# A change to a kernel

A Trainium2 kernel in Tile. Each change is traced through the code before it is run; then its result is given, and at the end why.

## The inputs

From the reference program:

~~~python
D_MODEL = 1024
BATCH = 1
SEQ = 256
DEPTH = 1
CTX_LEN = 256
GRID_W = 64
A_HEADS = 4
A_DK = 128
A_DV = 128
A_KW = A_HEADS * A_DK
A_VW = A_HEADS * A_DV
A_CHUNK = 64
B_WIDTH = 512
HYENA_ORDER = 2
HYENA_SHORT = 3
HYENA_EMB = 33
HYENA_BANDS = (HYENA_EMB - 1) // 2
HYENA_FFN = 64
HYENA_FAST_DECAY = 0.3
HYENA_SLOW_DECAY = 1.5
HYENA_TARGET = 1e-2
HYENA_SHIFT = 0.05
HYENA_L1_EPS = 1e-6
D_FF = 2816
N_MOD = 9
RMS_EPS = 1e-6
COL_V = 0
COL_FFW = COL_V + A_VW
COL_FBW = COL_FFW + A_KW
COL_Q = COL_FBW + A_KW
COL_G = COL_Q + A_KW
COL_HY = COL_G + A_VW
COL_MERGE = COL_HY + 3 * B_WIDTH
IN_COLS = COL_MERGE + 2 * D_MODEL
DEPTH_2 = 2
CHUNK = 64
SSD_HEAD_DIM = 64
SSD_WIDTH = D_MODEL // 2
SSD_HEADS = SSD_WIDTH // SSD_HEAD_DIM
SSD_GROUPS = 2
SSD_HPG = SSD_HEADS // SSD_GROUPS
SSD_STATE = 64
SSD_CONV = 4
SSD_XBC = SSD_WIDTH + 2 * SSD_GROUPS * SSD_STATE
RWKV_HEAD_DIM = 64
RWKV_WIDTH = D_MODEL // 4
RWKV_HEADS = RWKV_WIDTH // RWKV_HEAD_DIM
RWKV_DECAY_RANK = 32
def setup_inputs(seed=0):
    out = dict(first_inputs(seed))
    for name, value in second_inputs(seed + 1).items():
        if name != "x":
            out[name + "_2"] = value
    return out
def setup_inputs(seed=0):
    import zlib
    import numpy as np
    out = dict(_drawn_inputs(seed))
    spreads = {}
    factors = {'ctx': 5.38,
     'c_ctx': 4.169,
     'hgrn_lb_logits': 8.0,
     'hyena_conv_b': 4.546,
     'hyena_freq1': 3.112,
     'hyena_freq2': 4.166,
     'ssd_conv_b_2': 4.879,
     'ssd_norm_g_2': 4.275,
     'rwkv_w2_2': 3.471,
     'rwkv_a0_2': 5.182,
     'rwkv_ln_g_2': 8.0,
     'rwkv_ln_b_2': 6.212,
     'gla_b_a_2': 4.635,
     'gla_norm_g_2': 8.0,
     'moe_b_rg_2': 8.0,
     'moe_b_re_2': 5.254}
    for name, (base, spread) in spreads.items():
        noise = np.random.default_rng([zlib.crc32(name.encode()), seed]).standard_normal(out[name].shape)
        drawn = base * np.exp(spread * noise) if base else spread * noise
        out[name] = jnp.asarray(drawn.astype(out[name].dtype))
    for name, factor in factors.items():
        out[name] = (out[name] * factor).astype(out[name].dtype)
    return out
~~~

## The kernel

This version passes the check below. Parts that the changes do not touch are left out, as marked.

~~~python
import math
from contextlib import ExitStack
import numpy as np
import concourse.bass as bass
import concourse.tile as tile
from concourse import mybir
import concourse._compat as _compat
def _warn_once_fixed(msg, *args, **kwargs):
    pass
_compat.warn_once_per_call_stack = _warn_once_fixed
_compat.log.warn_once_per_call_stack = _warn_once_fixed
F32 = mybir.dt.float32
F32R = mybir.dt.float32r
I32 = mybir.dt.int32
U8 = mybir.dt.uint8
AF = mybir.ActivationFunctionType
OP = mybir.AluOpType
# ... lines 18 to 20 left out
T = 256
# ... lines 22 to 34 left out
def _pos_embed():
    q = D // 4
    om = (1.0 / (np.float32(10000.0) ** (np.arange(q, dtype=np.float32) / np.float32(q)))).astype(np.float32)
    rows = T // 64
# ... lines 39 to 45 left out
def _consts():
# ... lines 47 to 51 left out
    rows = [(2 * n + u, 1.0) for u in range(2)] + [(511 - 2 * n - u, -1.0) for u in range(2)]
# ... lines 53 to 57 left out
    tt = (np.arange(T, dtype=fp) / fp(T - 1)).astype(fp)
# ... lines 59 to 78 left out
    rows = np.arange(12)[None] * 128 + p[:, None]
# ... lines 80 to 84 left out
def _layout(inp):
# ... lines 86 to 90 left out
    vecs, off = [], 0
# ... lines 92 to 178 left out
def body(tc, I, out, dump=None, stop=99):
    nc = tc.nc
    V, S, G, PE, SP = _engines(nc)
    dump = dump or (lambda name, ap: None)
    def pool(es, name, bufs=1, space=None, side=None):
        kw = dict(space=space) if space is not None else {}
        if side:
            kw["side"] = side
        return es.enter_context(tc.tile_pool(name=name, bufs=bufs, reuse_waits="tile", **kw))
    es = ExitStack()
    with es:
# ... lines 190 to 194 left out
        split = pool(one, "split", 4)
        small = pool(one, "small", 2)
        ps = pool(one, "ps", 1, PSUM)
        ones = const.tile([128, 256], F32, name="ones")
        V.memset(ones, 1.0)
        vec = const.tile([128, I["vec"].shape[1]], F32, name="vec")
        ident = const.tile([128, 128], F32, name="ident")
# ... lines 202 to 210 left out
        eps6, eps5, eps12, eps64 = (eps[:, i:i + 1] for i in range(4))
        def vcol(name, i=0):
            o, n = VEC[name]
            return vec[:, o + i:o + i + 1]
# ... lines 215 to 251 left out
        def mod_round(r):
            pm = ps.tile([128, 512], F32, name="pm", bufs=1)
# ... lines 254 to 269 left out
            pt = ps.tile([128, 4, 4, 2], F32, name="misc", bufs=1)
# ... lines 271 to 294 left out
        def rms_scale(x):
# ... lines 296 to 301 left out
            rs = small.tile([128, 256], F32, name="rs", bufs=2)
# ... lines 303 to 319 left out
        def half_ffn(work, hx, idx, mi, between=None):
            n = 256 * len(hx)
            mg = small.tile([128, 8, 2], F32, name="mg")
            for g in range(NG):
# ... lines 324 to 330 left out
                hh = work.tile([128, 2, 512], F32R, name="hh")
                hl = work.tile([128, 2, 512], F32R, name="hl")
                for f in range(2):
                    pg = ps.tile([128, 512], F32, name="pg", bufs=2)
# ... lines 335 to 344 left out
                    p = ps.tile([128, 512], F32, name="pd", bufs=2)
# ... lines 346 to 376 left out
            p = ps.tile([128, 512], F32, name="pd", bufs=2)[:64, :256]
            PE.matmul(p, w1, zt, start=True, stop=True)
            sin_of(h1, p, hv(0), hv(1), (a, n))
            p = ps.tile([128, 512], F32, name="pd", bufs=2)[:64, :256]
# ... lines 381 to 388 left out
                    p = ps.tile([128, 512], F32, name="pg", bufs=2)
# ... lines 390 to 396 left out
                pn = ps.tile([128, 512], F32, name="pd", bufs=2)
# ... lines 398 to 415 left out
        with ExitStack() as e1:
# ... lines 417 to 419 left out
            with ExitStack() as e2:
# ... lines 421 to 429 left out
                rs = [rms_scale(x) for x in (hT, hc)]
# ... lines 431 to 445 left out
        with ExitStack() as e1:
# ... lines 447 to 488 left out
                    p = ps.tile([128, 512], F32, name="pg", bufs=2)
# ... lines 490 to 494 left out
            for c in range(2, 6):
                w = w_in(c)
                dr, hs_ = divmod(c - 2, 2)
                hh = slice(2 * hs_, 2 * hs_ + 2)
# ... lines 499 to 521 left out
                pt = ps.tile([128, 4, 128], F32, name="misc", bufs=1)
# ... lines 523 to 535 left out
            st = hgp.tile([128, 2, 4, 256], F32, name="st")
            ks = hgp.tile([128, 4, 256], F32, name="qk", bufs=4)
            V.tensor_add(ks, kx[:, 0], kx[:, 1])
            for tt in range(2):
                p = ps.tile([128, 4, 128], F32, name="pu", bufs=2)
                tk = slice(128 * tt, 128 * tt + 128)
# ... lines 542 to 544 left out
            for lv in range(8):
# ... lines 546 to 559 left out
                for tt in range(2):
                    p = ps.tile([128, 4, 128], F32, name="pu", bufs=2)
                    tk = slice(128 * tt, 128 * tt + 128)
# ... lines 563 to 577 left out
                p = ps.tile([128, 256], F32, name="pd", bufs=2)
# ... lines 579 to 603 left out
            for h in range(2):
                hh = slice(2 * h, 2 * h + 2)
# ... lines 606 to 638 left out
                    pe, po = (ps.tile([128, 512], F32, name="pd", bufs=2) for _ in range(2))
# ... lines 640 to 681 left out
                    p = ps.tile([128, 256], F32, name="pg", bufs=2)
# ... lines 683 to 687 left out
            hpool = pool(es, "hpool", side="right")
            hk = hpool.tile([128, 2, 1024], F32, name="hk")
# ... lines 690 to 700 left out
            yh, yl = ahi[:, :, 256:], alo[:, :, 256:]
# ... lines 702 to 717 left out
                    p = ps.tile([128, 256], F32, name="pd", bufs=2)
# ... lines 719 to 730 left out
        with ExitStack() as e1:
# ... lines 732 to 738 left out
            cen, rs, r2, nrm = (hp.tile([128, 256], F32, name=n) for n in ("cen", "rs2", "r2", "nrm"))
            p = sum_d(sq_w, 256)
            pc = sum_d(None, 256, lambda k: hT[:, k], "pu")
            S.activation(cen, pc[:, :256], AF.Copy)
            S.activation(rs, p[:, :256], AF.Ln, bias=eps6)
            S.activation(r2, rs, AF.Exp, scale=-1.0)
            S.activation(rs, rs, AF.Exp, scale=-0.5)
# ... lines 746 to 750 left out
            S.activation(nrm, nrm, AF.Ln, bias=eps5)
            S.activation(nrm, nrm, AF.Exp, scale=-0.5)
            V.tensor_mul(nrm, nrm, rs)
        act.close()
        one.close()
        if stop <= 3:
            tail.close()
            return
        ringa = pool(es, "ringa", 3)
        lnp = pool(es, "lnp")
        pb = pool(es, "psb", 1, PSUM)
        big = lambda: pb.tile([128, 1024], F32, name="big", bufs=2)
        bank = lambda n="pg": pb.tile([128, 512], F32, name=n, bufs=2)
        cf = const.tile([128, 536], F32, name="cf")
        SP.dma_start(cf, I["cf"])
        strict, incl, blk = cf[:, :128], cf[:, 128:256], cf[:, 256:384]
        smask = cf[:, :256].rearrange("p (u t) -> p u t", u=2)
        iota, w8 = cf[:, 384:448], cf[:, 448:456]
        rowc, lim, prs = cf[:, 456:468], cf[:, 468:516], cf[:, 516:532]
        hmask = cf[:, 532:536]
        CW = -math.exp(-0.5)
        V.tensor_sub(lvl[:, 1], lvl[:, 1], lvl[:, 0])
        cm = lnp.tile([128, 2, 6, 64], U8, name="cm")
        idc = lnp.tile([128, 64], F32, name="idc")
        for b in range(2):
# ... lines 776 to 807 stand in the diff
            mx = pool(mxs, "mx")
            vc = lambda n, i=0: vcol(f"{n}{l}", i)
            fl = lambda x: x.rearrange("p a t -> p (a t)")
            yh = mx.tile([128, 8, 256], F32R, name="yh")
            yl = mx.tile([128, 8, 256], F32R, name="yl")
            misc = mx.tile([128, 256], F32, name="miscp")
            sde = ExitStack()
            ax = pool(sde, "ax")
            ah = ax.tile([128, 8, 256], F32R, name="ah")
            al = ax.tile([128, 8, 256], F32R, name="al")
            if l == 0:
                x, nrm = hT
                for k in range(8):
                    V.scalar_tensor_tensor(x[:, k], x[:, k], vcol("ln_in_g", k), nrm, op0=OP.mult, op1=OP.mult)
                    S.activation(ah[:, k], x[:, k], AF.Identity, bias=vcol("ln_in_b", k))
                    V.scalar_tensor_tensor(al[:, k], x[:, k], vcol("ln_in_b", k), ah[:, k].bitcast(F32),
                                           op0=OP.add, op1=OP.subtract)
                    G.tensor_scalar(x[:, k], x[:, k], vcol("ln_in_b", k), None, op0=OP.add)
                dump("hn", x)
                for tt in range(2):
                    for kq in range(2):
                        p = bank("pd")
                        for k in range(4):
                            PE.transpose(p[:, 128 * k:128 * k + 128], x[:, 4 * kq + k, 128 * tt:128 * tt + 128], ident)
                        S.activation(hk[:, tt, 512 * kq:512 * kq + 512], p, AF.Copy)
                rwfree()
            else:
                for kq in range(4):
                    p = bank("pd").rearrange("p (k t) -> p k t", k=2)
                    for k in range(2):
                        for tt in range(2):
                            PE.transpose(p[:, k, 128 * tt:128 * tt + 128],
                                         hk[:, tt, 128 * (2 * kq + k):128 * (2 * kq + k) + 128], ident)
# ... lines 841 to 846 left out
            def wsp(t):
                r = []
                for h in range(2):
# ... lines 850 to 853 left out
                    for e, x in ((V, slice(0, 640)), (G, slice(640, 1024))):
                        e.tensor_tensor(lo[:, x], c[:, x], hi[:, x].bitcast(F32), op=OP.subtract)
                    r.append((hi, lo))
                return lambda o, n=128: tuple(x[:, o % 1024:o % 1024 + n] for x in r[o // 1024])
            def slot(c):
                t = ringa.tile([128, 2048], F32, name="wa")
                SP.dma_start(t, I["w_in2"][l, c])
                with ExitStack() as es_:
                    for i in last if c < 2 else ():
                        es_.enter_context(tc.issue_after(i.ins))
                    return wsp(t)
            def proj(w, j):
                p = bank("pg")[:, :256]
# ... lines 867 to 869 left out
            def y_split(t, c):
                S.activation(yh[:, c], t, AF.Copy)
                V.tensor_sub(yl[:, c], t, yh[:, c].bitcast(F32))
            sd = pool(sde, "sd")
            gl = pool(sde, "gl")
            rwe = ExitStack()
            rw = pool(rwe, "rw", side="right")
# ... lines 877 to 879 left out
            wr = lnp.tile([128, 8, 36], F32, name="wr")
            S.dma_start(wr, I["w_r"][l])
            rb = lnp.tile([128, 36], F32, name="rb")
            wrg = lnp.tile([128, 8, 36], F32, name="wrg")
            def router_weights():
                p = bank("pd")
                o = VEC[f"sm{l}"][0] + 2
                PE.matmul(p[:, :36], vec[:36, o:o + 1].to_broadcast([36, 128]), ident[:36, :36], start=True, stop=False)
                for k in range(8):
# ... lines 889 to 894 stand in the diff
            gg_, er, kk, rwv = (rw.tile([128, 2, 256], F32, name=n) for n in ("gg_", "er", "kk", "rwv"))
            wag, wag2 = wg_[:, 0], wg_[:, 1]
            S.dma_start(wag2, I["wag2"][l])
            wa2 = gl.tile([16, 128], F32, name="wa2")
            S.dma_start(wa2, I["wa2"][l])
            rwp = {}
            def shift(p, i, o):
                S.activation(o, p, AF.Identity, scale=omu[:, i:i + 1])
                V.scalar_tensor_tensor(o[:, 1:], p[:, :255], vc("mu", i), o[:, 1:], op0=OP.mult, op1=OP.add)
# ... lines 904 to 906 left out
            def g_rw():
# ... lines 908 to 910 left out
                S.activation(misc, proj(w, 1), AF.Copy)
# ... lines 912 to 914 left out
                for n, i in (("k", 0), ("r", 1), ("v", 2)):
# ... lines 916 to 920 left out
                    if i == 0:
                        for a, b, o in ((0, 32, sg), (32, 64, ai), (64, 128, gg_)):
                            p = bank("pd").rearrange("p (j t) -> p j t", j=2)
                            for j in range(2):
                                PE.matmul(p[:, j], wag2[a:b, 128 * j:128 * j + 128], wag[a:b], start=True, stop=True)
                                if o is sg:
                                    S.activation(sg[:, j], p[:, j], AF.Sigmoid, bias=vc("w0", j))
                                elif o is ai:
                                    S.activation(ai[:, j], p[:, j], AF.Sigmoid, bias=vc("a0", j))
# ... lines 930 to 1040 left out
                for tt in range(2):
                    gs = kk[:, tt]
# ... lines 1043 to 1104 left out
            rows = sd.tile([128, 256], F32, name="rows")
            rt = sd.tile([128, 2, 128], F32, name="rt")
# ... lines 1107 to 1140 left out
            def g_sd():
# ... lines 1142 to 1175 left out
                for c in range(2):
                    py = bank("pg").rearrange("p (c t) -> p c t", c=2)
                    for hp_ in range(2 * c, 2 * c + 2):
# ... lines 1179 to 1189 left out
                        for h in range(2):
# ... lines 1191 to 1194 left out
                            xs = slice(64 * hd, 64 * hd + 64)
# ... lines 1196 to 1221 left out
            def g_gate():
                lg = gl.tile([128, 256], F32, name="kg")
# ... lines 1224 to 1241 left out
            def g_gl():
# ... lines 1243 to 1256 left out
                for tt in range(2):
                    p = bank("pg")[:, :256]
                    tk = slice(128 * tt, 128 * tt + 128)
# ... lines 1260 to 1270 left out
                for lv in range(-1, 8):
# ... lines 1272 to 1287 left out
                    if lv < 7:
# ... lines 1289 to 1292 left out
                        mk = lvl[:, 0, lv].unsqueeze(1).rearrange("p a (n u h) -> p a u n h", u=2, h=h)[:, :, 1]
                        for tt in range(2):
                            V.copy_predicated(up(sa)[:, :, 64 // h * tt:64 // h * (tt + 1)],
                                              mk.to_broadcast([128, 4, 64 // h, h]),
# ... lines 1297 to 1302 left out
                og = qx[:, 0:2]
                p = bank("pd").rearrange("p (j t) -> p j t", j=2)
                for hd in range(4):
                    j, h = divmod(hd, 2)
                    hs = slice(64 * h, 64 * h + 64)
                    c = slice(64 * hd, 64 * hd + 64)
# ... lines 1309 to 1311 left out
                S.activation(og, p, AF.Copy)
                sq = q8[:, 0:2]
                S.activation(sq, og, AF.Square)
                p = bank("pd")
                PE.matmul(p, blk, fl(sq), start=True, stop=True)
                S.activation(fl(sq), p, AF.Ln, scale=1.0 / 64, bias=eps6)
                S.activation(sq, sq, AF.Exp, scale=-0.5)
                V.tensor_mul(gg, gg, sq)
                for j in range(2):
                    V.scalar_tensor_tensor(og[:, j], og[:, j], vc("gnorm", j), gg[:, j], op0=OP.mult, op1=OP.mult)
                y_split(og, slice(6, 8))
                dump(f"yg{l}", og)
                yield
            gens = {"r": g_rw(), "s": g_sd(), "g": g_gl(), "d": g_dt(), "a": g_gate()}
# ... lines 1326 to 1350 stand in the diff
                    w = wsp(t)
                    p = [bank(("pg", "pd")[s % 2])[:, :256] for tt in range(2)]
                    for h, tt in ((0, 0), (0, 1), (1, 0), (1, 1)) if s < 3 else ((0, 0), (1, 0), (0, 1), (1, 1)):
                        tk = slice(128 * tt, 128 * tt + 128)
                        for k in range(4 * h, 4 * h + 4):
                            mm3(p[tt], (yh[:, k, tk], yl[:, k, tk]), w(256 * k, 256), k == 0, k == 7)
# ... lines 1357 to 1400 stand in the diff
            e4 = lambda x: x.rearrange("p a (g e) -> p a g e", g=4)
            o8 = lambda x: x.unsqueeze(3).to_broadcast([128, 2, 4, 8])
            ge, ee = lg[:, :, 32:], e4(lg[:, :, :32])
            def first_max(x, shape, w, name):
                mxv, km = (rt.tile(shape[:-1], F32, name=name + n) for n in "ml")
                key, oh = (rt.tile(shape, F32, name=name + n) for n in "ko")
                wide = lambda t: t.unsqueeze(len(shape) - 1).to_broadcast(shape)
                V.tensor_reduce(mxv, x, axis=AX.X, op=OP.max)
                V.tensor_tensor(key, x, wide(mxv), op=OP.is_equal)
                V.tensor_tensor(key, key, w, op=OP.mult)
                V.tensor_reduce(km, key, axis=AX.X, op=OP.max)
                V.tensor_tensor(oh, key, wide(km), op=OP.is_equal)
                return mxv, oh
            w48 = w8.unsqueeze(1).unsqueeze(1).to_broadcast([128, 2, 4, 8])
            m1, oh1 = first_max(ee, [128, 2, 4, 8], w48, "e1")
            gm, ohg = first_max(ge, [128, 2, 4], w8[:, 4:].unsqueeze(1).to_broadcast([128, 2, 4]), "g")
            e2 = t48("e2")
            V.scalar_tensor_tensor(e2, oh1, -1e30, ee, op0=OP.mult, op1=OP.add)
            m2, oh2 = first_max(e2, [128, 2, 4, 8], w48, "e2")
            sm = rt.tile([128, 2, 32], F32, name="sm_")
            o12 = t48("o12")
            V.tensor_add(o12, oh1, oh2)
            V.tensor_tensor(e4(sm), o12, o8(ohg), op=OP.mult)
            p = bank("pd")
            PE.matmul(p[:, :32], strict, sm[:, 0], start=True, stop=True)
            PE.matmul(p[:, 32:64], ones[:, :128], sm[:, 0], start=True, stop=False)
            PE.matmul(p[:, 32:64], strict, sm[:, 1], start=False, stop=True)
            pm = mp.tile([128, 2, 32], F32, name="pm")
            V.scalar_tensor_tensor(pm, p[:, :64].rearrange("p (a e) -> p a e", a=2), 1.0, sm, op0=OP.add, op1=OP.mult)
            gt = mp.tile([128, 2, 32], F32, name="gt")
            key = mp.tile([128, 48], F32, name="key")
            novf = mp.tile([128, 1], I32, name="novf")
            def gates():
                gx_, d4 = t4("gx"), t4("d4")
                gw, dd, g1, g2 = sc("gw"), sc("dd"), sc("g1"), sc("g2")
                V.tensor_tensor(gx_, ge, gm.unsqueeze(2).to_broadcast([128, 2, 4]), op=OP.subtract)
                S.activation(gx_, gx_, AF.Exp)
                V.tensor_sub(d4, m2, m1)
                V.tensor_mul(d4, d4, ohg)
                V.tensor_reduce(dd, d4, axis=AX.X, op=OP.add)
                S.activation(dd, dd, AF.Exp)
# ... lines 1442 to 1446 left out
                for o, w in ((oh1, g1), (oh2, g2)):
                    V.tensor_tensor(o, o, w.unsqueeze(3).to_broadcast([128, 2, 4, 8]), op=OP.mult)
                V.tensor_add(o12, oh1, oh2)
                V.tensor_tensor(e4(gt), o12, o8(ohg), op=OP.mult)
                p2 = bank("pd")
                for tt in range(2):
                    PE.matmul(p2[:, :32], ones[:, :128], sm[:, tt], start=tt == 0, stop=tt == 1)
                c16 = rt.tile([128, 16, 1], F32, name="c16")
                V.tensor_reduce(c16, p2[:, :32].rearrange("p (a e) -> p a e", e=2), axis=AX.X, op=OP.max)
                fl48 = rt.tile([128, 48], F32, name="fl48")
                V.tensor_tensor(fl48.rearrange("p (r a) -> p r a", r=3),
                                c16.rearrange("p a o -> p o a").to_broadcast([128, 3, 16]),
                                lim.rearrange("p (r a) -> p r a", r=3), op=OP.is_gt)
# ... lines 1460 to 1574 stand in the diff
                                        m16.to_broadcast([128, 2, 16]), op=OP.mult)
                        V.tensor_reduce(dst[:, tt], tp, axis=AX.X, op=OP.add)
                V.tensor_scalar(pp.rearrange("p a e o -> p (a e o)"), pp.rearrange("p a e o -> p (a e o)"), off[:, 0],
                                None, op0=OP.subtract)
# ... lines 1579 to 1585 stand in the diff
                    t = slot_tile(rings, f"d{c % 9}")
                    G.indirect_dma_start(out=t, out_offset=None, in_=moe_rows,
# ... lines 1588 to 1601 stand in the diff
            dump(f"mix{l}", hk)
            if stop <= 4 + 2 * l:
                m[0].close()
                return
            last = moe(l, *m)
            if stop <= 5 + 2 * l:
                return
TABLES = {"natural_log_exp_and_others": (AF.Ln, AF.Exp), "sigmoid_and_others": (AF.Sigmoid, AF.Tanh),
          "exp_and_others": (AF.Exp, AF.Tanh)}
def _tables(nc):
    cur = nc.cur_bb.bb.instructions
    known = {f for t in TABLES.values() for f in t}
    for block in nc.main_func.blocks:
        ins = block.instructions
        fs = [(i, x.func) for i, x in enumerate(ins)
              if getattr(x, "func", None) in known | {AF.Silu, AF.Sin}]
        put, on, j = [], (), 0
        for j, (i, f) in enumerate(fs):
            if f in on:
                continue
            run = lambda t: next((m for m, (_, g) in enumerate(fs[j:]) if g not in t), len(fs))
            name = max(TABLES, key=lambda n: run(TABLES[n]))
            on = TABLES[name] if f in known else ()
            if on:
                put.append((i, name))
        for i, name in reversed(put):
            nc.scalar.preload_act_table_set(name)
            ins.insert(i, cur.pop())
def build(nc, arrays, dumps=None, stop=99, only=None):
    I = {}
    for k, v in arrays.items():
        I[k] = nc.dram_tensor(f"in_{k}_dram", v.shape, mybir.dt.from_np(v.dtype), kind="ExternalInput").ap()
    out = nc.dram_tensor("out_0_dram", (1, 256, 1024), F32, kind="ExternalOutput").ap()
    def dump(name, ap):
        if dumps is None or (only and name not in only):
            return
        o = nc.dram_tensor("dump_" + name, tuple(ap.shape), F32, kind="ExternalOutput").ap()
        dumps.append(name)
        nc.sync.dma_start(o, ap)
# ... lines 1641 to 1652 left out
~~~

## The check

Each version is built for the chip and then run in the instruction-level simulator with its race detector on. The run must end, and the outputs must be finite and agree with the reference within bounds. A version can fail by a data race, a semaphore race, a deadlock, NaN or inf, wrong values, a read of memory that it has not written, or a refusal by the build. The simulator fills memory that was never written with NaN and refuses most reads of bytes that still belong to an earlier tile. Tile gives a tile its slot at its first write; tiles of one tag take their slots in the order in which the code first writes them, while other ready work may be reordered; a deadlock over slots is found when the kernel is built. The race detector takes semaphore waits and drains, with what follows from them, as order. Queue order serves between TensorE's matmuls and transposes, except in the row-tile case below; on another engine it does not order a compute instruction's write after an earlier compute instruction's read, whatever the distance. It also counts as data races, when nothing orders them, two engines on one PSUM bank and 32-partition quadrant, reads included; two matmuls from different row tiles of one tiling mode into one bank and quadrant; and two Pool instructions in which different Q7 cores both read or both write the same 16 partitions, the cores being counted from each operand's start partition. A wait on an engine's compute instruction covers its earlier compute instructions. Most reads of SBUF or PSUM bytes last written under another tensor's name are refused, padding included.

## Change 1, to the kernel above

~~~diff
--- before.py
+++ after.py
@@ -776,32 +776,34 @@
             r = slice(64 * b, 64 * b + 64)
             G.tensor_copy(cm[r], lvl[r, :, :6, r])
             G.tensor_copy(idc[r], ident[r, r])
+        def stats(x):
+            st = lnp.tile([128, 4, 6], F32, name="lnst", bufs=2)
+            mv = lnp.tile([128, 4], F32, name="lnmv", bufs=2)
+            for c in range(4):
+                V.bn_stats(st[:, c], x[:, 256 * c:256 * c + 256])
+            V.bn_aggr(mv[:, :2], st.rearrange("p c s -> p (c s)"))
+            S.activation(mv[:, 2:3], mv[:, 1:2], AF.Ln, bias=eps5)
+            return mv, S.activation(mv[:, 2:3], mv[:, 2:3], AF.Exp, scale=-0.5)
         def norm(x, o, gb=None):
             for tt in range(2):
-                st = lnp.tile([128, 4, 6], F32, name="lnst", bufs=2)
-                mv = lnp.tile([128, 4], F32, name="lnmv", bufs=2)
-                for c in range(4):
-                    V.bn_stats(st[:, c], x[:, tt, 256 * c:256 * c + 256])
-                V.bn_aggr(mv[:, :2], st.rearrange("p c s -> p (c s)"))
-                S.activation(mv[:, 2:3], mv[:, 1:2], AF.Ln, bias=eps5)
-                ia = S.activation(mv[:, 2:3], mv[:, 2:3], AF.Exp, scale=-0.5)
+                mv, ia = stats(x[tt])
                 if gb is None:
-                    iv = V.tensor_scalar(o[:, tt], x[:, tt], mv[:, 0:1], mv[:, 2:3], op0=OP.subtract, op1=OP.mult)
+                    iv = V.tensor_scalar(o[:, tt], x[tt], mv[:, 0:1], mv[:, 2:3], op0=OP.subtract, op1=OP.mult)
                 else:
-                    V.scalar_tensor_tensor(x[:, tt], x[:, tt], mv[:, 0:1], gb[0], op0=OP.subtract, op1=OP.mult)
-                    iv = V.scalar_tensor_tensor(o[:, tt], x[:, tt], mv[:, 2:3], gb[1], op0=OP.mult, op1=OP.add)
+                    V.scalar_tensor_tensor(o[:, tt], x[tt], mv[:, 0:1], gb[0], op0=OP.subtract, op1=OP.mult)
+                    iv = V.scalar_tensor_tensor(o[:, tt], o[:, tt], mv[:, 2:3], gb[1], op0=OP.mult, op1=OP.add)
+                if gb is not None:
+                    SP.dma_start(out[0, 128 * tt:128 * tt + 128], o[:, tt])
             return ia, iv
         def lnrow(t, l, i):
             r = I["lnrow"]
             SP.dma_start(t, bass.AP(tensor=r.tensor, offset=r.offset + (4 * l + i) * 1024, ap=[[0, 128], [1, 1024]]))
             return t
-        RINGS = ("d8 a b0 b1 b2 b3 d7 d6 d5 b4 d4 d3 d2 d1 d0 a a c0 e0").split()
-        ROUND = RINGS[:12] + ["h"] + RINGS[12:]
-        ring_of = lambda i: RINGS[i] if i < len(RINGS) else ROUND[(i - len(RINGS)) % len(ROUND)]
+        RINGS = ("d8 a b0 b1 b2 b3 d7 d6 d5 b4 d4 d3 d2 d1 d0 a a c0 c1 c2 c3 m0").split()
         def slots(es_, name, n, **kw):
             return {f"{name}{i}": pool(es_, f"ring{name}{i}", 1, **kw) for i in range(n)}
         def slot_tile(rs, n):
-            return rs[n].tile([128, 2048], F32, name="hk" if n == "h" else "w" + n)
+            return rs[n].tile([128, 2048], F32, name="w" + n)
         def mixer(l, hT, rwfree, last):
             mxs = ExitStack()
             sp_ = pool(mxs, "split4", 3)
@@ -889,6 +891,11 @@
                     PE.matmul(p[:, :36], vcol(f"ln1_b{l}", k).to_broadcast([128, 128]), wr[:, k], start=False, stop=k == 7)
                 S.activation(rb, p[:, :36], AF.Copy)
                 V.tensor_tensor(wrg, wr, vcols(f"ln1_g{l}").unsqueeze(2).to_broadcast([128, 8, 36]), op=OP.mult)
+                p = bank("pd")
+                for k in range(8):
+                    PE.matmul(p[:, :36], ones[:, :128], wrg[:, k], start=k == 0, stop=k == 7)
+                V.scalar_tensor_tensor(wrg, p[:, :36].unsqueeze(1).to_broadcast([128, 8, 36]), -1.0 / 1024, wrg,
+                                       op0=OP.mult, op1=OP.add)
             omu = rw.tile([128, 7], F32, name="omu")
             V.tensor_scalar(omu, vcols(f"mu{l}"), -1.0, 1.0, op0=OP.mult, op1=OP.add)
             wg_ = rw.tile([128, 2, 256], F32, name="kt_")
@@ -1326,25 +1333,27 @@
             mes = ExitStack()
             def rw_done():
                 rwe.close()
-                mr = pool(mes, "mr", side="right")
-                acc = mr.tile([128, 2, 1024], F32, name="acc")
+                rs = slots(mes, "m", 1, side="right")
                 if l:
+                    t = slot_tile(rs, "m0")
                     for i, op in ((2, OP.mult), (3, OP.add)):
-                        r = lnrow(acc[:, i - 2], 0, i)
+                        r = lnrow(t[:, 1024 * (i - 2):1024 * (i - 1)], 0, i)
                         for tt in range(2):
                             for c in range(4):
                                 c = slice(256 * c, 256 * c + 256)
                                 G.tensor_tensor(hk[:, tt, c], hk[:, tt, c], r[:, c], op=op)
-                rows = [lnrow(acc[:, i], l, i) for i in range(2)]
-                return acc, rows, slots(mes, "b", 5, side="right")
+                rs.update(slots(mes, "b", 5, side="right"))
+                return rs
             done = None
             for step in ORDER + "r" + "sg" * 20:
                 if next(gens[step], "end") == "end" and step == "r" and not done:
                     done = rw_done()
-            acc, rows, rings = done
+            rings = done
             sde.close()
             rings.update(slots(mes, "d", 9, side="right"), a=ringa)
             def out_proj():
+                xT = slot_tile(rings, "m0").rearrange("p (k t) -> p k t", k=8)
+                pr_, px = big(), big()
                 for s in range(4):
                     t = slot_tile(rings, "a")
                     SP.dma_start(t, I["w_out2"][l, s])
@@ -1357,44 +1366,35 @@
                     for tt in range(2):
                         c = hk[:, tt, 256 * s:256 * s + 256]
                         V.scalar_tensor_tensor(c, c, 4 ** 0.25, p[tt], op0=OP.mult, op1=OP.add)
+                    q = px[:, 512 * (s % 2):512 * (s % 2) + 512]
+                    for tt in range(2):
+                        tk = slice(128 * tt, 128 * tt + 128)
+                        for k in range(2):
+                            PE.transpose(q[:, 256 * tt + 128 * k:256 * tt + 128 * k + 128],
+                                         hk[:, tt, 256 * s + 128 * k:256 * s + 128 * k + 128], ident)
+                        i, o = q[:, 256 * tt:256 * tt + 256].rearrange("p (k t) -> p k t", k=2), xT[:, 2 * s:2 * s + 2, tk]
+                        if tt:
+                            V.tensor_copy(o, i)
+                        else:
+                            S.activation(o, i, AF.Copy)
+                        for k in (2 * s, 2 * s + 1):
+                            PE.matmul(pr_[:, 512 * tt:512 * tt + 36], xT[:, k, tk], wrg[:, k], start=k == 0, stop=k == 7)
+                return pr_
             router_weights()
-            out_proj()
+            pr_ = out_proj()
             mxs.close()
-            return mes, rings, acc, rows, wrg, rb
-        def moe(l, mes, rings, acc, rows, wrg, rb):
-            nonlocal hk
-            rings.update(slots(mes, "c", 1), h=hpool)
-            mpa = pool(mes, "mpa")
+            return mes, rings, pr_, rb
+        def moe(l, mes, rings, pr_, rb):
+            rings.update(slots(mes, "c", 4))
             mp = pool(mes, "mp")
-            norm(hk, hk)
-            kh = mpa.tile([128, 2, 1024], F32R, name="kh")
-            kl = mpa.tile([128, 2, 1024], F32R, name="kl")
+            rt = pool(mes, "rt")
+            lg = rt.tile([128, 2, 36], F32, name="lgt")
             for tt in range(2):
-                S.activation(kh[:, tt], hk[:, tt], AF.Copy)
-                V.tensor_sub(kl[:, tt], hk[:, tt], kh[:, tt].bitcast(F32))
-            rp = ExitStack()
-            mp2 = []
-            rt = pool(rp, "rt")
-            pr_ = bank("pg")
-            for tt in range(2):
-                xT = rt.tile([128, 8, 128], F32, name="xT", bufs=2)
-                for q in range(2):
-                    p = bank("pd").rearrange("p (k t) -> p k t", k=4)
-                    for k in range(4):
-                        PE.transpose(p[:, k], hk[:, tt, 128 * (4 * q + k):128 * (4 * q + k) + 128], ident)
-                    if q:
-                        V.tensor_copy(xT[:, 4 * q:4 * q + 4], p)
-                    else:
-                        S.activation(xT[:, 4 * q:4 * q + 4], p, AF.Copy)
-                for k in range(8):
-                    PE.matmul(pr_[:, 36 * tt:36 * tt + 36], xT[:, k], wrg[:, k], start=k == 0, stop=k == 7)
-            for tt in range(2):
-                G.tensor_mul(hk[:, tt], hk[:, tt], rows[0])
-                G.tensor_add(hk[:, tt], hk[:, tt], rows[1])
-            dump(f"x1{l}", hk)
-            lg = rt.tile([128, 2, 36], F32, name="lgt")
-            V.tensor_tensor(lg, pr_[:, :72].rearrange("p (a e) -> p a e", a=2), rb.unsqueeze(1).to_broadcast([128, 2, 36]),
-                            op=OP.add)
+                mv, _ = stats(hk[:, tt])
+                V.scalar_tensor_tensor(lg[:, tt], pr_[:, 512 * tt:512 * tt + 36], mv[:, 2:3], rb, op0=OP.mult, op1=OP.add)
+                V.tensor_scalar(mv[:, 3:4], mv[:, 0:1], -1.0, None, op0=OP.mult)
+                S.activation(hk[:, tt], hk[:, tt], AF.Identity, bias=mv[:, 3:4])
+                S.activation(hk[:, tt], hk[:, tt], AF.Copy, scale=mv[:, 2:3])
             t4 = lambda n: rt.tile([128, 2, 4], F32, name=n)
             t48 = lambda n: rt.tile([128, 2, 4, 8], F32, name=n)
             sc = lambda n: rt.tile([128, 2, 1], F32, name=n)
@@ -1460,115 +1460,165 @@
                 V.tensor_tensor_scan(key, ones[:, :48], fl48, 0.0, op0=OP.mult, op1=OP.add)
                 V.tensor_copy(novf, key[:, 47:48])
                 V.tensor_mul(key, key, fl48)
-                rp.close()
-                mp2.append(pool(mes, "mp2"))
-                rings.update(slots(mes, "e", 1, side="right"))
                 dump(f"gt{l}", gt)
                 dump(f"pm{l}", pm)
-            wide = lambda x, n: x.unsqueeze(3).to_broadcast([128, 2, n, 64])
+            wide = lambda x: x.unsqueeze(3).to_broadcast([128, 2, 2, 64])
             f1 = lambda x: x.rearrange("p e c -> p (e c)")
-            def gather(slots, n):
-                oh = mp.tile([128, 2, 4, 64], F32R, name="oh_")[:, :, :n]
-                V.tensor_tensor(oh, iota.unsqueeze(1).unsqueeze(1).to_broadcast([128, 2, n, 64]), wide(slots, n), op=OP.is_equal)
-                xs = mpa.tile([128, 8, 256], F32, name="xs_")
-                nk = 16 // n
-                for k0 in range(0, 8, nk):
-                    px = big().rearrange("p (k c) -> p k c", k=nk)
-                    for k in range(nk):
-                        d = slice(128 * (k0 + k), 128 * (k0 + k) + 128)
-                        for i, (x, tt) in enumerate(((kh, 0), (kl, 0), (kh, 1), (kl, 1))):
-                            PE.matmul(px[:, k], x[:, tt, d], f1(oh[:, tt]), start=i == 0, stop=i == 3)
-                    for k in range(nk):
-                        o, g_, b_ = xs[:, k0 + k, :64 * n], vcol(f"ln1_g{l}", k0 + k), vcol(f"ln1_b{l}", k0 + k)
+            acc = [big() for _ in range(2)]
+            last = None
+            def run(f, fixed=True):
+                nonlocal last
+                with tc.issue_after(last) if last is not None and fixed else ExitStack():
+                    last = f().ins
+            def tokens(slots, gate):
+                oh = mp.tile([128, 2, 2, 64], F32, name="oh_", bufs=2)
+                V.tensor_tensor(oh, iota.unsqueeze(1).unsqueeze(1).to_broadcast([128, 2, 2, 64]), wide(slots), op=OP.is_equal)
+                xs = mp.tile([128, 8, 128], F32, name="xs_")
+                def half(h):
+                    px = bank("pd").rearrange("p (k c) -> p k c", k=4)
+                    for k in range(4):
+                        c = 4 * h + k
+                        for tt in range(2):
+                            i = PE.matmul(px[:, k], hk[:, tt, 128 * c:128 * c + 128], f1(oh[:, tt]), start=tt == 0, stop=tt == 1)
+                        g_, b_ = vcol(f"ln1_g{l}", c), vcol(f"ln1_b{l}", c)
                         if k % 2:
-                            V.tensor_scalar(o, px[:, k], g_, b_, op0=OP.mult, op1=OP.add)
+                            V.tensor_scalar(xs[:, c], px[:, k], g_, b_, op0=OP.mult, op1=OP.add)
                         else:
-                            S.activation(o, px[:, k], AF.Identity, scale=g_, bias=b_)
-                return oh, xs
-            def expert_pair(oh, xs, gate, wsl, then, first=False):
-                og = mp.tile([128, 2, 2, 64], F32, name="og_")
-                G.tensor_tensor(og, oh.bitcast(F32), wide(gate, 2), op=OP.mult)
-                pgu = []
-                for m in range(2):
-                    p = bank("pg")
-                    for hf in range(2):
-                        w = [wsl(m, e, hf) for e in range(2)]
-                        for k in range(4):
-                            for e in range(2):
-                                i = PE.matmul(p[64 * e:64 * e + 64], xs[:, 4 * hf + k, 64 * e:64 * e + 64],
+                            S.activation(xs[:, c], px[:, k], AF.Identity, scale=g_, bias=b_)
+                    return i
+                def places():
+                    og = mp.tile([128, 2, 2, 64], F32, name="og_")
+                    G.tensor_tensor(og, oh, wide(gate), op=OP.mult)
+                    return og
+                return xs, half, places
+            def scatter(c, sl, yh, yl, first=False, final=True):
+                def f():
+                    for tt in range(2):
+                        o = acc[tt][:, 512 * c:512 * c + 512]
+                        PE.matmul(o, sl[:, tt], yh, start=first, stop=False)
+                        i = PE.matmul(o, sl[:, tt], yl, start=False, stop=final)
+                    return i
+                return f
+            def expert_pair(tk, wsl, late=None, nxt=lambda: None, head=(), fixed=True, first=False, final=True):
+                xs, _, places = tk
+                og = places()
+                do = lambda f: run(f, fixed)
+                pgu = [bank("pg"), bank("pg")]
+                def gate_up(m, hf):
+                    w = [wsl(m, e, hf) for e in range(2)]
+                    for k in range(4):
+                        for e in range(2):
+                            i = PE.matmul(pgu[m][64 * e:64 * e + 64], xs[:, 4 * hf + k, 64 * e:64 * e + 64],
                                           w[e][:, 512 * k:512 * k + 512], start=hf + k == 0, stop=hf + k == 4)
-                    pgu.append(p)
-                with tc.issue_after(i.ins):
-                    nxt = then()
-                pt = bank("pd").rearrange("p (a t) -> p a t", a=4)
-                for tt in range(2):
-                    PE.transpose(pt[:, tt], f1(og[:, tt]), ident)
+                    return i
+                for hf in range(2):
+                    if head:
+                        do(lambda: head(hf))
+                    do(lambda: gate_up(0, hf))
+                hh = mp.tile([128, 512], F32, name="hh_")
+                S.activation(hh, pgu[0], AF.Silu)
+                for hf in range(2):
+                    do(lambda: gate_up(1, hf))
+                V.tensor_mul(hh, hh, pgu[1])
+                if late:
+                    do(late)
+                ph = bank("pg").rearrange("p (a t) -> p a t", a=4)
+                def turn_hidden():
+                    for f in range(4):
+                        i = PE.transpose(ph[:, f], hh[:, 128 * f:128 * f + 128], ident)
+                    return i
+                do(turn_hidden)
+                ht = mp.tile([128, 512], F32, name="hh_").rearrange("p (f t) -> p f t", f=4)
+                V.tensor_copy(ht[:, :2], ph[:, :2])
+                S.activation(ht[:, 2:], ph[:, 2:], AF.Copy)
+                pt = bank("pg").rearrange("p (a t) -> p a t", a=4)
+                def turn_slots():
+                    for tt in range(2):
+                        i = PE.transpose(pt[:, tt], f1(og[:, tt]), ident)
+                    return i
+                do(turn_slots)
+                nx = nxt()
+                if nx:
+                    for h in range(2):
+                        do(lambda: nx[1](h))
                 gs = mp.tile([128, 1], F32, name="gs_")
                 sl = mp.tile([128, 2, 128], F32R, name="sl_")
                 V.tensor_reduce(gs, pt[:, :2].rearrange("p a t -> p (a t)"), axis=AX.X, op=OP.add)
                 V.tensor_scalar(sl, pt[:, :2], 0.0, None, op0=OP.is_gt)
-                hh = mp2[0].tile([128, 512], F32, name="hh_")
-                S.activation(hh, pgu[0], AF.Silu)
-                V.tensor_mul(hh, hh, pgu[1])
-                p = bank("pd").rearrange("p (a t) -> p a t", a=4)
-                for f in range(4):
-                    PE.transpose(p[:, f], hh[:, 128 * f:128 * f + 128], ident)
-                ht = mp2[0].tile([128, 512], F32, name="hh_").rearrange("p (f t) -> p f t", f=4)
-                V.tensor_copy(ht, p)
-                p = big()
-                for c in range(2):
+                pd = []
+                def down(c):
+                    p = bank("pd")
                     w = [wsl(2, e, c) for e in range(2)]
-                    cs_ = slice(512 * c, 512 * c + 512)
                     for f in range(4):
                         for e in range(2):
-                            PE.matmul(p[64 * e:64 * e + 64, cs_], ht[:, f, 64 * e:64 * e + 64],
-                                      w[e][:, 512 * f:512 * f + 512], start=f == 0, stop=f == 3)
-                for c in range(2):
-                    cs_ = slice(512 * c, 512 * c + 512)
-                    yh = mp2[0].tile([128, 512], F32R, name="yh_")
-                    yl = mp2[0].tile([128, 512], F32R, name="yl_")
-                    S.activation(yh, p[:, cs_], AF.Copy, scale=gs)
-                    V.scalar_tensor_tensor(yl, p[:, cs_], gs, yh.bitcast(F32), op0=OP.mult, op1=OP.subtract)
-                    for tt in range(2):
-                        p_ = bank("pd")
-                        PE.matmul(p_, sl[:, tt], yh, start=True, stop=False)
-                        PE.matmul(p_, sl[:, tt], yl, start=False, stop=True)
-                        if first:
-                            V.scalar_tensor_tensor(acc[:, tt, cs_], hk[:, tt, cs_], 4 ** 0.25, p_, op0=OP.mult, op1=OP.add)
-                        else:
-                            V.tensor_add(acc[:, tt, cs_], acc[:, tt, cs_], p_)
-                return nxt
-            ox = gather(pm[:, :, :4], 4)
+                            i = PE.matmul(p[64 * e:64 * e + 64], ht[:, f, 64 * e:64 * e + 64],
+                                          w[e][:, 512 * f:512 * f + 512], start=f == 0, stop=f == 3)
+                    pd.append(p)
+                    return i
+                def leave(c):
+                    yh = mp.tile([128, 512], F32R, name="yh_")
+                    yl = mp.tile([128, 512], F32R, name="yl_")
+                    S.activation(yh, pd[c], AF.Copy, scale=gs)
+                    V.scalar_tensor_tensor(yl, pd[c], gs, yh.bitcast(F32), op0=OP.mult, op1=OP.subtract)
+                    return scatter(c, sl, yh, yl, first, final)
+                do(lambda: down(0))
+                now = leave(0)
+                do(lambda: down(1))
+                do(now)
+                return leave(1), nx
+            cnt = 0
+            def next_slot():
+                nonlocal cnt
+                cnt += 1
+                return slot_tile(rings, RINGS[(cnt - 1) % len(RINGS)])
+            tk = tokens(pm[:, :, :2], gt[:, :, :2])
             gates()
+            late = None
             for pr in range(16):
+                e2_ = slice(2 * pr + 2, 2 * pr + 4)
                 def wsl(m, e, hf):
-                    t = slot_tile(rings, ring_of(12 * pr + 4 * m + 2 * hf + e))
+                    t = next_slot()
                     SP.dma_start(t, I["moe"][l, 2 * pr + e, m, hf])
                     return t
-                j, e0 = pr % 2, 2 * pr
-                more = lambda: gather(pm[:, :, e0 + 2:e0 + 6], 4) if j and pr < 15 else None
-                ox = expert_pair(ox[0][:, :, 2 * j:2 * j + 2], ox[1][:, :, 128 * j:128 * j + 128],
-                                 gt[:, :, e0:e0 + 2], wsl, more, pr == 0) or ox
+                late, nx = expert_pair(tk, wsl, late, lambda: tokens(pm[:, :, e2_], gt[:, :, e2_]) if pr < 15 else None,
+                                       () if pr else tk[1], True, pr == 0, pr == 15)
+                tk = nx
+                if pr == 1:
+                    t, u = next_slot(), next_slot().rearrange("p (a d) -> p a d", a=2)
+                    rows = [lnrow(t[:, 1024 * i:1024 * i + 1024], l, i) for i in range(2)]
+                    for tt in range(2):
+                        G.tensor_mul(u[:, tt], hk[:, tt], rows[0])
+                        G.tensor_add(u[:, tt], u[:, tt], rows[1])
+                        S.activation(u[:, tt], u[:, tt], AF.Copy, scale=4 ** 0.25)
+                if pr == 3:
+                    def residual():
+                        for tt in range(2):
+                            for c in range(2):
+                                c = slice(512 * c, 512 * c + 512)
+                                i = PE.matmul(acc[tt][:, c], ident, u[:, tt, c], start=False, stop=False)
+                        return i
+                    run(residual)
+            run(late)
             if l:
                 t = slot_tile(rings, "b0")
                 rows = [lnrow(t[:, 1024 * i:1024 * i + 1024], l, 2 + i) for i in range(2)]
-            ctr = mp2[0].tile([128, 1], F32, name="ctr")
+            ctr = mp.tile([128, 1], F32, name="ctr")
             V.memset(ctr, 0.0)
             moe_rows = I["moe"].rearrange("l e m h p f -> (l e m h p) f")
             n = nc.values_load(novf[0:1, 0:1], min_val=0, max_val=12)
             with tc.For_i(0, n) as _:
                 V.tensor_scalar(ctr, ctr, 1.0, None, op0=OP.add)
-                s48 = mp2[0].tile([128, 3, 16], F32, name="s48")
+                s48 = mp.tile([128, 3, 16], F32, name="s48")
                 V.tensor_scalar(s48.rearrange("p r a -> p (r a)"), key, ctr, None, op0=OP.is_equal)
-                off = mp2[0].tile([128, 1, 1], F32, name="off")
-                t48 = mp2[0].tile([128, 48], F32, name="t48")
+                off = mp.tile([128, 1, 1], F32, name="off")
+                t48 = mp.tile([128, 48], F32, name="t48")
                 V.tensor_mul(t48, s48.rearrange("p r a -> p (r a)"), lim)
                 V.tensor_reduce(off[:, 0], t48, axis=AX.X, op=OP.add)
-                m16 = mp2[0].tile([128, 1, 16], F32, name="m16")
+                m16 = mp.tile([128, 1, 16], F32, name="m16")
                 V.tensor_add(m16[:, 0], s48[:, 0], s48[:, 1])
                 V.tensor_add(m16[:, 0], m16[:, 0], s48[:, 2])
-                tp = mp2[0].tile([128, 2, 16], F32, name="tp")
-                pp, gp = mp2[0].tile([128, 2, 2, 1], F32, name="pp"), mp2[0].tile([128, 2, 2, 1], F32, name="gp")
+                tp = mp.tile([128, 2, 16], F32, name="tp")
+                pp, gp = mp.tile([128, 2, 2, 1], F32, name="pp"), mp.tile([128, 2, 2, 1], F32, name="gp")
                 for src, dst in ((pm, pp), (gt, gp)):
                     for tt in range(2):
                         V.tensor_tensor(tp, src[:, tt].rearrange("p (a e) -> p e a", e=2),
@@ -1579,7 +1629,7 @@
                 V.tensor_mul(tp[:, 0], m16[:, 0], prs)
                 V.tensor_reduce(off[:, 0], tp[:, 0], axis=AX.X, op=OP.add)
                 V.tensor_scalar(off[:, 0], off[:, 0], 1536.0, float(l * 32 * 768), op0=OP.mult, op1=OP.add)
-                ri = mp2[0].tile([128, 12], I32, name="ri")
+                ri = mp.tile([128, 12], I32, name="ri")
                 V.tensor_scalar(ri, rowc, off[:, 0], None, op0=OP.add)
                 def wsl2(m, e, hf):
                     c = (3 * e + m) * 2 + hf
@@ -1588,14 +1638,11 @@
                                          in_offset=bass.IndirectOffsetOnAxis(ap=ri[:, c:c + 1], axis=0))
                     return t
                 one_ = lambda x: x.rearrange("p a e o -> p a (e o)")
-                expert_pair(*gather(one_(pp), 2), one_(gp), wsl2, lambda: None)
-            hk = hpool.tile([128, 2, 1024], F32, name="hk")
-            last = norm(acc, hk, rows if l else None)
-            if l == 1:
-                for tt in range(2):
-                    SP.dma_start(out[0, 128 * tt:128 * tt + 128], hk[:, tt])
+                tk = tokens(one_(pp), one_(gp))
+                expert_pair(tk, wsl2, None, lambda: None, tk[1], False)[0]()
+            end = norm(acc, hk, rows if l else None)
             mes.close()
-            return last
+            return end
         last = ()
         for l in range(2):
             m = mixer(l, (hT, nrm), tail.close, last)
~~~

### Trace

1. The hunks, in order.
- `stats(x)` is split out of `norm`. `norm` takes `x[tt]`, writes `o` instead of `x` in place, and DMAs `o` to `out` when `gb` is given.
- `RINGS` is rewritten without `ROUND`, ring "e" or ring "h". `slot_tile` always names `"w" + n`.
- `router_weights` centres `wrg` using a "pd" bank.
- `rw_done` has a new right-side ring `m0` in place of `acc`.
- `out_proj` adds the transposes of `hk` into `px`, the copies into `xT` (slot `m0`) and the router matmuls into `pr_`. Both `pr_` and `px` are `big` tiles.
- `moe` has rings c0..c3. `hk` is normalised in place without gain, and the `kh`/`kl` split is dropped.
- `acc` becomes two `big` PSUM tiles, so every bank of the tag "big" is held.
- Expert pairs are chained with `run`/`issue_after`. Tags are `oh_` (2), and `xs_`, `og_`, `hh_`, `gs_`, `sl_`, `yh_`, `yl_` (1 each).
- Weight slots come from `next_slot()`. At `pr == 1` two extra slots `t, u` are taken, and at `pr == 3` `residual` reads `u`.
- The tail loop and the final `norm(acc, hk, ...)` are reworked.

2. `stats` and `norm`. `mv` has four columns: 0 and 1 from `bn_aggr`, 2 from Ln then Exp, and 3 written by `V.tensor_scalar(mv[:, 3:4], ...)` before the bias reads it. With `gb`, `o[:, tt]` is written from `x[tt]` and then re-read. In the last norm `x[tt]` is `acc[tt]` in PSUM, and each vector instruction has only that one PSUM tensor input, which the Trainium skill's PSUM page allows. In layer 0, `rows if l else None` gives None, so nothing goes to `out`. This closes.

3. Router algebra. Logits were sum((x-mean)*rstd*g*w) + rb. Centring gives w' = wrg - colsum(wrg)/1024, and sum(x*w') = sum((x-mean)*wrg). The printed lines are `ones` times each `wrg[:, k]`, accumulated over k = 0..7, scaled by -1/1024 and added. The logit line is then `pr_ * mv[:, 2:3] + rb`. The values agree.

4. PSUM in `out_proj`. `pr_` columns 0..35 and 512..547 lie in two banks, so each bank has one open group over s = 0..3 (k = 0 starts, k = 7 stops). `px` alternates banks by `s % 2`, and transposes accumulate nothing. Could `acc = [big() for _ in range(2)]` starve for slots? `pr_` is last read by the two `lg` lines and `px` by the s = 3 copies, both ahead of the first scatter. Both slots are then free. This closes.

5. Accumulation in `acc`. Each (tt, c) is its own bank. At pr = 0, `first` gives `start=True` on the `yh` matmul only. All later ones in the pairs use `start=False`, so the written bits stay set and they add. `residual` also adds with `start=False`, through `ident`. The arithmetic is right.

6. Single-buffer tags over one pair. `hh` is released by `turn_hidden` before `ht` is written. `yh_` for c = 1 is written after `now`, the c = 0 scatter, and is read by `late` in the next pair before that pair's `leave(0)`. `sl_` of pair n is last read by `late` in pair n+1, ahead of the new `sl_` write after `turn_slots`. The "pg" tag gives `pgu[0]`, `pgu[1]`, `ph`, `pt`: `ph` waits for the Silu read and `pt` for the multiply, both of which precede. The "pd" tag gives two halves, then two `down` tiles. No cycle here.

7. Ring slots, by hand. RINGS indices: 0 d8, 1 a, 2 b0, 3 b1, 4 b2, 5 b3, 6 d7, 7 d6, 8 d5, 9 b4, 10 d4, 11 d3, 12 d2, 13 d1, 14 d0, 15 a, 16 a, 17 c0, 18 c1, 19 c2, 20 c3, 21 m0. The length is 22. The three "a" entries match `ringa` with 3 buffers, and every other ring has 1. A pair takes 2*2*2 = 8 slots in `gate_up` and 2*2 = 4 in `down`, so 12.
- pr 0: draws 0..11, d8 to d3.
- pr 1: draws 12..23, d2 to m0, then d8, a.
- After pr 1: `t` is draw 24, 24 mod 22 = 2, b0. `u` is draw 25, index 3, b1.
- pr 2: draws 26..37, indices 4..15, b2 to a.
- pr 3: draws 38..49. Draws 38..43 are a, c0, c1, c2, c3, m0. Draws 44, 45 are d8, a. Draws 46..49 are b0, b1, b2, b3.

8. Is `u` released before draw 47 wants b1? `u` is written by the `G.tensor_mul` / `G.tensor_add` / `S.activation` lines after pair 1. Its last reader is `PE.matmul(acc[tt][:, c], ident, u[:, tt, c], ...)` inside `residual`, which runs under `if pr == 3:` after `expert_pair` for pr 3 has returned. Draw 47 is taken inside that same pair: in `down(0)`, `w = [wsl(2, e, c) for e in range(2)]` draws 46 (b0) and 47 (b1). Tag `wb1` has one slot, so the weight DMA needs `u` released, and the release depends on all accessors of `u`, `residual` included.

9. Could `residual` be hoisted ahead of `down(0)` to break this? `run(residual)` keeps `fixed=True`, so it issues after `last`, the scatter of `do(now)`. That scatter follows `down(1)`, which follows `down(0)`; `now` also reads `yh` made from `pd[0]`, the output of `down(0)`. Even without the `issue_after` edge, `residual` writes the same `acc` banks as that c = 0 scatter and is traced after it. The order is forced twice.

10. The cycle: DMA into b1 (draw 47) waits for the release of `u`; that waits for `residual`; `residual` waits for scatter c = 0 of pair 3; the scatter waits for `down(0)`; `down(0)` reads the tile the DMA fills. It occurs in layer 0 already and does not depend on timing. Draw 46 (b0) is harmless, since `t` is last read by the Pool adds.

11. Remaining places. In the tail loop `slot_tile(rings, f"d{c % 9}")` uses c = 0..11. Reuses d0..d2 at c = 9..11 are weights of the second expert, while gate_up asks for c = 0 and c = 6 together and then 1 and 7. c = 9 is m = 1, hf = 1, e = 1 and d0 was consumed in the first gate_up. c = 10 and 11 are down weights and d1, d2 were consumed by then. This closes. In `rw_done`, `m0` holds the layer rows before `xT`, and the Pool reads free it. Space: `mpa` (8 KiB each for `kh`, `kl`, `xs_`) goes and c1..c3 (24 KiB) arrive, while the e ring also goes, so growth is small.

12. Weighing. The certain fault is the slot cycle on `wb1` in pair 3, met while the schedule is built. Nothing traced ahead of it looks like an operand refusal. The forecast is a deadlock over slots found at build.

Verdict before the run: it deadlocks (chance of passing: 3 in 100).

### Result

The version deadlocked.

~~~text
DeadlockException: Deadlock detected!
Tile wb1_11272 (needed by I-11273, InstDMACopy from kernel.py::1581) is waiting for a slot of tag 'wb1' (without tag= or offset=, a tile's tag is its name) of pool 'ringb1' (bufs=1); all of that tag's slots are held by wb1_11016.
Tile wb0_11494 (needed by I-11495, InstDMACopy from kernel.py::1581) is waiting for a slot of tag 'wb0' (without tag= or offset=, a tile's tag is its name) of pool 'ringb0' (bufs=1); all of that tag's slots are held by wb0_11270.
Tile wb2_11556 (needed by I-11557, InstDMACopy from kernel.py::1581) is waiting for a slot of tag 'wb2' (without tag= or offset=, a tile's tag is its name) of pool 'ringb2' (bufs=1); all of that tag's slots are held by wb2_11287.
Tile wb3_11558 (needed by I-11559, InstDMACopy from kernel.py::1581) is waiting for a slot of tag 'wb3' (without tag= or offset=, a tile's tag is its name) of pool 'ringb3' (bufs=1); all of that tag's slots are held by wb3_11289.
Tile wd7_11573 (needed by I-11574, InstDMACopy from kernel.py::1581) is waiting for a slot of tag 'wd7' (without tag= or offset=, a tile's tag is its name) of pool 'ringd7' (bufs=1); all of that tag's slots are held by wd7_11315.
Tile wd6_11575 (needed by I-11576, InstDMACopy from kernel.py::1581) is waiting for a slot of tag 'wd6' (without tag= or offset=, a tile's tag is its name) of pool 'ringd6' (bufs=1); all of that tag's slots are held by wd6_11317.
Tile wd5_11597 (needed by I-11598, InstDMACopy from kernel.py::1581) is waiting for a slot of tag 'wd5' (without tag= or offset=, a tile's tag is its name) of pool 'ringd5' (bufs=1); all of that tag's slots are held by wd5_11327.
Tile wb4_11599 (needed by I-11600, InstDMACopy from kernel.py::1581) is waiting for a slot of tag 'wb4' (without tag= or offset=, a tile's tag is its name) of pool 'ringb4' (bufs=1); all of that tag's slots are held by wb4_11329.
[cut]
~~~

## Trying a fix

Step 10 found it: `wb1_11272` is draw 47 of pair 3, and its holder `wb1_11016` is `u`. The `wb0` line shows draw 68 behind draw 46, a consequence. The last read of `u` must precede draw 47; pair 2 draws neither b0 nor b1.

~~~diff
--- before.py
+++ after.py
@@ -1591,5 +1591,5 @@
                         G.tensor_add(u[:, tt], u[:, tt], rows[1])
                         S.activation(u[:, tt], u[:, tt], AF.Copy, scale=4 ** 0.25)
-                if pr == 3:
+                if pr == 2:
                     def residual():
                         for tt in range(2):
~~~

Pair 2 takes draws 26 to 37, indices 4 to 15, so `residual` can run after it with `u` intact, and b1 is free before draw 47. The `acc` banks were started by the two scatters of pair 0, the second of them issued in pair 1, and the sum is unchanged. No tile is added. The risk is what the build had not reached: the tail loop, or a race in the new PSUM order. No race in that order is visible in the printed lines. Chance of passing: 82 in 100.

The patched version passed the check.

The run confirms the pair count: with `residual` after pair 2 the schedule builds and the outputs agree with the reference, though nothing was run on a chip. It cures the fault and adds no order beyond a new place in the chain. It gives up slack: the work that fills `u` now has one pair, not two, before TensorE reads it. No other printed borrow needs mending.

## Why change 1 failed

The rule, from the message and the `bufs=1` pools, is that a slot returns only after the old tile's last access, so the last reader of a borrowed slot has to be able to run before anything that needs the ring's next draw.

Before the change, `acc` had its own pool, and the lent slot was that of `hk`, as ring "h". Its first draw was 19 + 12 = 31, in pair 2, while the last read of `hk` stood under `first`, in pair 0.

On a chip. The build stops while the instructions are being ordered, so no program exists and nothing reaches a chip.

The trace in hindsight. The forecast was right. Steps 7 and 8 decided it: 12 draws per pair over a list of 22 names put `u` and draw 47 both at index 3. Step 9 showed that `residual` cannot move ahead of `down(0)`, which makes the wait a cycle. The space remark in step 11 formed no total, and it left out the 4 KiB `xs_` now in `mp` and the pool `rt`, which now stays open; the pass of the patched version settles that for the same pools. The pass also showed no second fault behind the deadlock.

To carry over. When a tile is borrowed from a rotating list of rings, work out the draw number at which its slot comes round again, and check that no reader of the tile waits for anything that needs that draw. A reader written before the draw does not wait for it through its data; one written after it is safe only if neither its data, nor an added order, nor a slot that it needs ties it to work that uses the new tile.
